# A change to a kernel

A Trainium2 kernel in Tile. Each change is traced through the code before it is run; then its result is given, and at the end why.

## The inputs

From the reference program:

~~~python
D_MODEL = 2048
BATCH = 1
SEQ = 256
DEPTH = 2
N_MIXERS = 2
N_HGRN_LAYERS = (DEPTH + N_MIXERS - 1) // N_MIXERS
N_NSA_LAYERS = DEPTH // N_MIXERS
RMS_EPS = 1e-6
HGRN_HEAD_DIM = 128
HGRN_HEADS = D_MODEL // HGRN_HEAD_DIM
HGRN_WIDTH = HGRN_HEADS * HGRN_HEAD_DIM
HGRN_CHUNK = 64
NSA_HEAD_DIM = 128
NSA_HEADS = D_MODEL // NSA_HEAD_DIM
NSA_KV_GROUPS = 4
NSA_HPG = NSA_HEADS // NSA_KV_GROUPS
NSA_WIDTH = NSA_HEADS * NSA_HEAD_DIM
NSA_KV_WIDTH = NSA_KV_GROUPS * NSA_HEAD_DIM
N_BRANCH = 3
CMP_BLOCK = 32
CMP_STRIDE = 16
SEL_BLOCK = 64
N_SELECT = 16
WINDOW = 512
PHI_HIDDEN = 128
Q_BLOCK = 32
NSA_PROJ_SIZES = (NSA_WIDTH,) + (NSA_KV_WIDTH,) * 6 + (NSA_HEADS * N_BRANCH, NSA_WIDTH)
NSA_PROJ = sum(NSA_PROJ_SIZES)
NUM_BUCKETS = 32
MAX_DISTANCE = 128
NEG_INF = -1e30
FORCE_SCORE = 1e9
kernel_name = "hybrid_hgrn2_nsa_interleaved"
_first_inputs = setup_inputs
_narrow_inputs = setup_inputs
~~~

The reference program's inputs, by name, type and shape:

~~~text
x: float32 [1, 256, 2048]
norm_gains: float32 [2, 2048]
final_gain: float32 [2048]
rel_bias: float32 [32, 16]
hgrn_lb: float32 [3, 2048]
hgrn_w_in: float32 [1, 2048, 8192]
hgrn_head_gain: float32 [1, 128]
hgrn_w_out: float32 [1, 2048, 2048]
nsa_w_in: float32 [1, 2048, 7216]
nsa_pe_k: float32 [1, 32, 128]
nsa_pe_v: float32 [1, 32, 128]
nsa_phi_k_w1: float32 [1, 4096, 128]
nsa_phi_k_b1: float32 [1, 128]
nsa_phi_k_w2: float32 [1, 128, 128]
nsa_phi_v_w1: float32 [1, 4096, 128]
nsa_phi_v_b1: float32 [1, 128]
nsa_phi_v_w2: float32 [1, 128, 128]
nsa_w_out: float32 [1, 2048, 2048]
~~~

## The kernel

This version passes the check below. Parts that the changes do not touch are left out, as marked.

~~~python
from contextlib import ExitStack
import concourse.bass as bass
import concourse.tile as tile
from concourse import mybir
from concourse._compat import with_exitstack
from concourse.masks import make_identity
F32 = mybir.dt.float32
F32R = mybir.dt.float32r
I32 = mybir.dt.int32
U32 = mybir.dt.uint32
AF = mybir.ActivationFunctionType
ALU = mybir.AluOpType
AX = mybir.AxisListType
P = 128
D = 2048
S = 256
KT = D // P
NH = 16
HD = 128
G = 4
EPS = 1e-6
NEG = -1e30
PIECE = 1024
RAW_BUFS = 6
SPLIT_BUFS = 4
LOAD_AHEAD = 8
SPLIT_AHEAD = 4
BIAS_BUFS = 2
SILU_SLOT = (2, 1, 2, 0)
CMP_BLOCK = 32
CMP_STRIDE = 16
NCMP = (S - CMP_BLOCK) // CMP_STRIDE + 1
QSCALE = HD ** -0.5
BUCKETS = 32
T5_LO = [0, 1, 2, 3, 4, 5, 6, 7, 8, 9, 10, 11, 12, 13, 14, 15]
T5_LO += [min(n for n in range(16, 129) if n ** 16 >= 16 ** 16 * 8 ** k) for k in range(16)]
C_Q, C_KC, C_VC, C_KS, C_VS, C_KW, C_VW, C_GATE, C_Z = 0, 2048, 2560, 3072, 3584, 4096, 4608, 5120, 5168
@with_exitstack
def kernel_body(ctx: ExitStack, tc: tile.TileContext, x, norm_gains, final_gain, rel_bias,
# ... lines 40 to 45 left out
    const = ctx.enter_context(tc.tile_pool(name="const", bufs=1))
    dram = ctx.enter_context(tc.tile_pool(name="dram", bufs=1, space=bass.MemoryType.DRAM))
    raws = ctx.enter_context(tc.tile_pool(name="raws", bufs=RAW_BUFS))
    splits = ctx.enter_context(tc.tile_pool(name="splits", bufs=SPLIT_BUFS))
    psm = ctx.enter_context(tc.tile_pool(name="psm", bufs=4, space=bass.MemoryType.PSUM))
    psa = ctx.enter_context(tc.tile_pool(name="psa", bufs=4, space=bass.MemoryType.PSUM))
    ypool = ctx.enter_context(tc.tile_pool(name="ypool", bufs=1))
    ctx.enter_context(tc.manual_schedule())
    def main_bank():
        return psm.tile([P, 512], F32, tag="main", name="mainps")
    def aux_bank():
        return psa.tile([P, 512], F32, tag="aux", name="auxps")
    gn = const.tile([32, P], F32, name="gn")
    nc.scalar.dma_start(gn, norm_gains.rearrange("a (h d) -> (a h) d", d=P))
    ident = const.tile([P, P], F32, name="ident")
    make_identity(nc, ident)
    nc.scalar.activation(ident[:, 0:1], ident[:, 0:1], AF.Identity)
    mhalf = const.tile([P, 8], F32, name="mhalf")
    nc.gpsimd.memset(mhalf, -0.5)
    def rstd_of(dst, ssq, n):
        nc.gpsimd.tensor_scalar(dst, ssq, 1.0 / n, EPS, op0=ALU.mult, op1=ALU.add)
        nc.gpsimd.tensor_tensor(dst, dst, mhalf[:, :dst.shape[-1]], op=ALU.pow)
    def bcast_rows(dst, scaled, rstd):
        yield
        tp = aux_bank()
        for tt in range(2):
            nc.tensor.transpose(tp[:, tt * P:(tt + 1) * P], rstd[:, tt:tt + 1].to_broadcast([P, P]), ident)
        yield
        nc.vector.tensor_copy(dst, tp[:, :S])
        nc.vector.tensor_scalar(scaled, tp[:, :S], QSCALE, None, op0=ALU.mult)
# ... lines 76 to 79 left out
    def per_piece(ncols):
        return max(1, PIECE // ncols)
    def add_own(load, fn, done=None):
        plan.append((dict(load=load, fn=fn, done=done, before=None), None, bool(done)))
    def add_chunk(w, c0, ncols, kind, src, done=None, before=None, late=False, extra=None, cuts=None):
        n = max(1, PIECE // ncols)
        if cuts is None:
            cuts = [list(range(k, min(k + n, KT))) for k in range(0, KT, n)]
        ch = dict(w=w, c0=c0, n=ncols, kind=kind, src=src, done=done, before=before, late=late)
        for i, kts in enumerate(cuts):
            plan.append((ch, kts, i == len(cuts) - 1))
            for more in (extra or {}).get(i, ()):
                more()
    def emit_load(i):
        ch, kts, _ = plan[i]
        raw = raws.tile([P, PIECE], F32, tag="raw", name="raw")
        if ch is None or "load" in ch:
            (kts if ch is None else ch["load"])(raw)
            return raw
        n = ch["n"]
        nc.sync.dma_start(raw[:, :len(kts) * n].rearrange("p (k c) -> p k c", c=n),
                          ch["w"][kts[0] * P:(kts[-1] + 1) * P, ch["c0"]:ch["c0"] + n]
                          .rearrange("(k p) c -> p k c", p=P))
        return raw
    def emit_hi(i):
        ch, kts, _ = plan[i]
        raw = loaded.pop(i)
        if ch is None:
            return None
        m = PIECE if kts is None else len(kts) * ch["n"]
        hi = splits.tile([P, PIECE], F32R, tag="hi", name="hi")
        nc.scalar.copy(hi[:, :m], raw[:, :m])
        return raw, hi
    def emit_lo(i):
        ch, kts, _ = plan[i]
        if ch is None:
            return
        m = PIECE if kts is None else len(kts) * ch["n"]
        raw, hi = parts[i]
        lo = splits.tile([P, PIECE], F32R, tag="lo", name="lo")
        nc.vector.tensor_sub(lo[:, :m], raw[:, :m], hi[:, :m].bitcast(F32))
        if kts is None:
            parts[i] = hi, lo
            return
        parts[i] = [t[:, :m].rearrange("p (k c) -> p k c", c=ch["n"]) for t in (hi, lo)]
    def mm3(dst, ah, al, bh, bl, first, last):
        for n, (a, b) in enumerate(((ah, bh), (ah, bl), (al, bh))):
            nc.tensor.matmul(dst, a, b, start=first and n == 0, stop=last and n == 2, skip_group_check=True)
    def emit_products(i, between=None):
        ch, kts, last = plan[i]
# ... lines 130 to 144 left out
        def feature_major(k, hv, lv):
            for f in range(n // P):
                fs = slice(f * P, (f + 1) * P)
                mm3(ch["ps"][f // 2][:, (f % 2) * S:(f % 2 + 1) * S], hv[:, fs], lv[:, fs],
                    ah[:, k, :], al[:, k, :], k == 0 and f % 2 == 0, k == KT - 1)
        def token_major(k, hv, lv, tts):
            for tt in tts:
                ts = slice(tt * P, (tt + 1) * P)
                mm3(ch["ps"][tt], ah[:, k, ts], al[:, k, ts], hv, lv, k == 0 and (tt == 0 or not ch["one"]),
                    k == KT - 1)
# ... lines 155 to 163 left out
        for j, k in enumerate(kts):
# ... lines 165 to 168 left out
            if j == 0 and between:
                between()
    def run(gen, delay=0):
        def late():
            for _ in range(2 * delay):
                yield
            yield from gen
        steps.append(late())
    def advance():
        for g in list(steps):
            try:
                next(g)
            except StopIteration:
                steps.remove(g)
    def drain():
        while steps:
            advance()
    def beyond(i, ahead):
        while ahead > 0 and i < len(plan):
            ahead -= plan[i][0] is not None
            i += 1
        return i
    def prefetch(i, ahead):
        n = len(plan)
        while state["hi"] < beyond(i, ahead):
            parts[state["hi"]] = emit_hi(state["hi"])
            state["hi"] += 1
        while state["lo"] < beyond(i, ahead - 1):
            emit_lo(state["lo"])
            state["lo"] += 1
        while state["load"] < min(n, i + LOAD_AHEAD, state["lo"] + RAW_BUFS):
            loaded[state["load"]] = emit_load(state["load"])
            state["load"] += 1
    def start_piece(i):
        while state["hi"] <= min(i, len(plan) - 1):
            j = state["hi"]
            ch, kts, _ = plan[j]
            if ch and ch["before"]:
                ch["before"](kts)
            prefetch(j, 1)
            while state["lo"] <= j:
                emit_lo(state["lo"])
                state["lo"] += 1
            prefetch(j, 0)
    def flush():
        start_piece(2)
        finished = None
        for i, (ch, kts, last) in enumerate(plan):
            starting = ch is not None and ch["before"]
            if ch is not None:
                if finished:
                    finished()
                    finished = None
                advance()
            if not starting:
                prefetch(i, SPLIT_AHEAD)
            if ch is None:
                continue
            emit_products(i, (lambda: start_piece(i + 3)) if starting else None)
            if last and ch["done"]:
                finished = lambda ch=ch: ch["done"](ch.get("ps"))
            advance()
    x1_dram = dram.tile([S, D], F32, name="x1_dram")
    brev_dram = dram.tile([P, NH, 384], F32, name="brev_dram")
    ctxs = {n: ExitStack() for n in ("xg", "start")}
    xgp = ctxs["xg"].enter_context(tc.tile_pool(name="xgp", bufs=1))
    xh = xgp.tile([P, KT, S], F32R, name="xh")
    xl = xgp.tile([P, KT, S], F32R, name="xl")
    yh = ypool.tile([P, KT, S], F32R, name="yh")
    yl = ypool.tile([P, KT, S], F32R, name="yl")
    rstd0 = const.tile([P, 2], F32, name="rstd0")
    rstd1 = const.tile([P, 2], F32, name="rstd1")
    rbc = const.tile([P, S], F32, name="rbc")
    rbcq = const.tile([P, S], F32, name="rbcq")
    pcol = const.tile([P, 2, P], F32, name="pcol")
    gcol = const.tile([P, 32], F32, name="gcol")
    lb = const.tile([P, NH], F32, name="lb")
    oml = const.tile([P, NH], F32, name="oml")
    masks = const.tile([P, 6, 32], U32, name="masks")
    rowmask = const.tile([P, 1], F32, name="rowmask")
    rb2 = rbc[:, None, :].to_broadcast([P, 2, S])
    rbq2 = rbcq[:, None, :].to_broadcast([P, 2, S])
    pair = lambda ap: ap.rearrange("p (a t) -> p a t", a=2)
    hgain = pcol[:, 0, 48:49]
    sp = ctxs["start"].enter_context(tc.tile_pool(name="start", bufs=1))
    xt = sp.tile([P, 2, D], F32, name="xt")
    ssqp = sp.tile([P, 2, 4], F32, name="ssqp")
    ssq = sp.tile([P, 2], F32, name="ssq")
    junk = sp.tile([P, 512], F32, name="junk")
    def load_x(c):
        cs = slice(c * 256, (c + 1) * 256)
        nc.sync.dma_start(xt[:, :, cs], x_rows[:, cs].rearrange("(t p) c -> p t c", p=P))
    def split_x(kts):
        if kts[0] % 2:
            return
        c = kts[0] // 2
        tp = aux_bank()
        for i in range(2):
            for tt in range(2):
                k = 2 * c + i
                nc.tensor.transpose(tp[:, i * S + tt * P:i * S + (tt + 1) * P], xt[:, tt, k * P:(k + 1) * P], ident)
        for i in range(2):
            k = 2 * c + i
            nc.scalar.activation(xh[:, k, :], tp[:, i * S:(i + 1) * S], AF.Identity, scale=gcol[:, k:k + 1])
        for i in range(2):
            k = 2 * c + i
            nc.vector.scalar_tensor_tensor(xl[:, k, :], tp[:, i * S:(i + 1) * S], gcol[:, k:k + 1],
                                           xh[:, k, :].bitcast(F32), op0=ALU.mult, op1=ALU.subtract)
    def norm_x():
        for _ in range(3):
            yield
        for c in range(4):
            for tt in range(2):
                nc.scalar.activation(junk, xt[:, tt, c * 512:(c + 1) * 512], AF.Square,
                                     accum_out=ssqp[:, tt, c:c + 1])
                yield
                yield
        nc.vector.reduce_sum(ssq, ssqp, axis=AX.X)
        rstd_of(rstd0, ssq, D)
    prow = sp.tile([P, 2, P], F32, name="prow")
    brev = const.tile([NH, 384], F32, name="brev")
    rb = sp.tile([BUCKETS, NH], F32, name="rb")
    def setup():
        si = sp.tile([P, 32], I32, name="si")
        ti = sp.tile([P, 32], I32, name="ti")
        nc.gpsimd.iota(si, pattern=[[0, 32]], base=0, channel_multiplier=1)
        nc.gpsimd.iota(ti, pattern=[[1, 32]], base=0, channel_multiplier=0)
        pidx = sp.tile([P, 1], F32, name="pidx")
        nc.gpsimd.iota(pidx, pattern=[[0, 1]], base=0, channel_multiplier=1, allow_small_or_imprecise_dtypes=True)
        thr = sp.tile([P, 7, 32], F32, name="thr")
        for l in range(7):
            nc.gpsimd.memset(thr[:, l], float(2 ** l // 2))
        bk = sp.tile([BUCKETS, 256], F32, name="bk")
        for b in range(BUCKETS):
            n0, n1 = T5_LO[b], (T5_LO[b + 1] if b + 1 < BUCKETS else 256)
            nc.gpsimd.memset(bk[:, 256 - n1:256 - n0], float(b))
        nc.gpsimd.memset(brev[:, 256:], NEG)
        for _ in range(6):
            yield
        nc.vector.tensor_scalar(si, si, 31, None, op0=ALU.bitwise_and)
        xi = sp.tile([P, 32], I32, name="xi")
        nc.vector.tensor_tensor(xi, si, ti, op=ALU.bitwise_xor)
        nc.vector.tensor_scalar(rowmask, pidx, float(CMP_BLOCK - 1), None, op0=ALU.is_ge)
        oneh = sp.tile([BUCKETS, 256], F32, name="oneh")
        nc.vector.tensor_scalar(oneh, bk, pidx[:BUCKETS], None, op0=ALU.is_equal)
        gt = sp.tile([P, 32], F32, name="gt")
        nc.vector.tensor_tensor(gt, ti, si, op=ALU.is_ge)
        xf = sp.tile([P, 32], F32, name="xf")
        nc.gpsimd.tensor_copy(xf, xi)
        yield
        yield
        cg = sp.tile([P, 7, 32], F32, name="cg")
        nc.vector.tensor_tensor(cg, xf[:, None, :].to_broadcast([P, 7, 32]), thr, op=ALU.is_ge)
        nc.vector.tensor_mul(cg, cg, gt[:, None, :].to_broadcast([P, 7, 32]))
        mf = sp.tile([P, 6, 32], F32, name="mf")
        nc.vector.tensor_sub(mf, cg[:, 0:6], cg[:, 1:7])
        nc.gpsimd.tensor_copy(masks, mf)
        yield
        yield
        yield
        pp = aux_bank()
        for i in range(2):
            nc.tensor.transpose(pp[:, i * P:(i + 1) * P], prow[:, i, :], ident)
        nc.tensor.matmul(pp[:NH, 256:512], rb, oneh, start=True, stop=True)
        yield
        nc.vector.tensor_copy(pcol.rearrange("p a b -> p (a b)"), pp[:, :2 * P])
        nc.vector.tensor_copy(brev[:, :256], pp[:NH, 256:512])
        yield
        lb3 = pcol[:, 0, 0:48].rearrange("p (a h) -> p a h", a=3)
        lbm = sp.tile([P, NH], F32, name="lbm")
        lbe = sp.tile([P, 3, NH], F32, name="lbe")
        nc.vector.tensor_max(lbm, lb3[:, 0], lb3[:, 1])
        nc.vector.tensor_max(lbm, lbm, lb3[:, 2])
        nc.vector.tensor_sub(lbe, lb3, lbm[:, None, :].to_broadcast([P, 3, NH]))
        yield
        nc.scalar.activation(lbe, lbe, AF.Exp)
        lbs = sp.tile([P, NH], F32, name="lbs")
        yield
        nc.vector.tensor_add(lbs, lbe[:, 0], lbe[:, 1])
        nc.vector.tensor_add(lbs, lbs, lbe[:, 2])
        nc.vector.reciprocal(lbs, lbs)
        nc.vector.tensor_mul(lb, lbe[:, 0], lbs)
        nc.vector.tensor_scalar(oml, lb, -1.0, 1.0, op0=ALU.mult, op1=ALU.add)
    def store_bias():
        for i in range(4):
            hs = slice(4 * i, 4 * i + 4)
            nc.gpsimd.dma_start(brev_dram[:, hs].rearrange("p h j -> h p j"),
                                brev[hs, None, :].to_broadcast([4, P, 384]))
            for _ in range(4):
                yield
    HG = {}
    def f_of(s, ps):
        for a in range(2):
            HG["F", a] = HG["pool"].tile([P, 512], F32, tag=f"Fg{a}", name="Fg")
            HG["K", a] = HG["pool"].tile([P, 512], F32, tag=f"Kg{a}", name="Kg")
            nc.vector.tensor_mul(pair(HG["K", a]), pair(ps[a]), rb2)
        yield
        yield
        for a in range(2):
            nc.scalar.activation(HG["F", a], HG["K", a], AF.Sigmoid)
            nc.scalar.activation(HG["K", a], HG["K", a], AF.Sigmoid, scale=-1.0)
            yield
            yield
        for a in range(2):
            Fg, Kg = HG["F", a], HG["K", a]
            for h in range(2):
                hs = slice(h * S, (h + 1) * S)
                c = 4 * s + 2 * a + h
                nc.vector.tensor_scalar(Fg[:, hs], Fg[:, hs], oml[:, c:c + 1], lb[:, c:c + 1],
                                        op0=ALU.mult, op1=ALU.add)
                nc.vector.tensor_scalar(Kg[:, hs], Kg[:, hs], oml[:, c:c + 1], None, op0=ALU.mult)
            yield
            yield
    def q_done(ps):
        for a in range(2):
            QQ = HG["pool"].tile([P, 2, 512], F32, tag=f"QQ{a}", name="QQ")
            nc.vector.tensor_mul(pair(QQ[:, 0]), pair(ps[a]), rbq2)
            HG["Q", a] = QQ
    def v_done(ps):
        vt = HG["pool"].tile([P, 2, 512], F32, tag="vt", name="vt")
        for tt in range(2):
            nc.scalar.activation(vt[:, tt], ps[tt], AF.Copy, scale=rstd0[:, tt:tt + 1])
        HG["v"] = vt
    def z_done(ps):
        sz = HG["pool"].tile([P, 2, 512], F32, tag="sz", name="sz")
        for tt in range(2):
            nc.scalar.activation(sz[:, tt], ps[tt], AF.Silu, scale=rstd0[:, tt:tt + 1])
        HG["z"] = sz
    def scores_of(a):
        Fg, Kg, QQ = HG["F", a], HG["K", a], HG["Q", a]
        ST, S32 = HG["ST", a], HG["S32", a]
        nc.vector.tensor_mul(QQ[:, 1], QQ[:, 0], Fg)
        TT = HG["pool"].tile([P, 512], F32, tag="TT", name="TT")
        T, off = Fg, 0
        yield
        bank = [aux_bank(), aux_bank(), None]
        lev = [b.rearrange("p (l j t) -> p l j t", l=4, j=4) for b in bank[:2]]
        for l, h in enumerate((1, 2, 4, 8, 16, 32, 64, 128)):
            if h <= 16:
                i0, i1 = (0, 2) if l == 0 else (l + 1, l + 2)
                dst = lev[i0 // 4]
                q0 = 0 if l == 0 else 1
                for j in range(4):
                    for b in range(4):
                        cs = slice(j * P + 32 * b, j * P + 32 * b + 32)
                        nc.tensor.matmul(dst[32 * b:32 * b + 32, i0 % 4:(i1 - 1) % 4 + 1, j, :], Kg[:, cs],
                                         QQ[:, q0:2, cs], start=True, stop=True, tile_position=(0, 32 * b))
            elif h == 32:
                for j in range(4):
                    for b in (0, 2):
                        c = j * P + 32 * b
                        nc.tensor.matmul(lev[1][32 * b:32 * b + 32, 2, j, :], Kg[:, c:c + 32],
                                         QQ[:, 1, c + 32:c + 64], start=True, stop=True, tile_position=(0, 32 * b))
            elif h == 64:
                bank[2] = aux_bank()
                for j in range(4):
                    nc.tensor.matmul(bank[2][0:64, j * 64:j * 64 + 64], Kg[:, j * P:j * P + 64],
                                     QQ[:, 1, j * P + 64:j * P + 128], start=True, stop=True)
            else:
                for hh in range(2):
                    nc.tensor.matmul(bank[2][:, 256 + hh * P:256 + (hh + 1) * P], Kg[:, hh * S:hh * S + P],
                                     QQ[:, 1, hh * S + P:(hh + 1) * S], start=True, stop=True)
            yield
            if h < 128:
                n = 512 // (2 * h)
                Tv = T.rearrange("p (n two) -> p n two", two=2)
                Qv = QQ[:, 1].rearrange("p (n two h) -> p n two h", two=2, h=h)
                Kv = Kg.rearrange("p (n two h) -> p n two h", two=2, h=h)
                nc.vector.tensor_mul(Qv[:, :, 1], Qv[:, :, 1], Tv[:, :, 0:1].to_broadcast([P, n, h]))
                nc.vector.tensor_mul(Kv[:, :, 0], Kv[:, :, 0], Tv[:, :, 1:2].to_broadcast([P, n, h]))
                if h < 64:
                    Tn = TT[:, off:off + n]
                    off += n
                    nc.vector.tensor_mul(Tn, Tv[:, :, 0], Tv[:, :, 1])
                    T = Tn
            if h == 8:
                for i in range(4):
                    nc.vector.copy_predicated(S32, masks[:, i, None, :].to_broadcast([P, 4, 32]), lev[0][:, i])
            elif h == 32:
                for i in range(4, 6):
                    nc.vector.copy_predicated(S32, masks[:, i, None, :].to_broadcast([P, 4, 32]), lev[1][:, i - 4])
                for b in (0, 2):
                    rs = slice(32 * b, 32 * b + 32)
                    nc.scalar.copy(ST[rs, :, 0:3:2, 32 * b + 32:32 * b + 64],
                                   lev[1][rs, 2].rearrange("p (h t) c -> p h t c", h=2))
                for b in range(4):
                    rs = slice(32 * b, 32 * b + 32)
                    nc.gpsimd.tensor_copy(ST[rs, :, 0:3:2, rs], S32[rs].rearrange("p (h t) c -> p h t c", h=2))
            elif h == 128:
                nc.scalar.copy(ST[0:64, :, 0:3:2, 64:128],
                               bank[2][0:64, 0:256].rearrange("p (h t c) -> p h t c", h=2, t=2))
                nc.vector.tensor_copy(ST[:, :, 1, :], bank[2][:, 256:512].rearrange("p (h c) -> p h c", h=2))
            yield
    def mix_of(s, a):
        hg = HG["pool"]
        ST, vt, sz = HG["ST", a], HG["v"], HG["z"]
        yield
        o = aux_bank()
        ov = o.rearrange("p (t h d) -> p t h d", t=2, h=2)
        for hh in range(2):
            vs = [vt[:, tt, (2 * a + hh) * P:(2 * a + hh + 1) * P] for tt in range(2)]
            nc.tensor.matmul(ov[:, 0, hh], ST[:, hh, 0], vs[0], start=True, stop=True)
            nc.tensor.matmul(ov[:, 1, hh], ST[:, hh, 1], vs[0], start=True, stop=False)
            nc.tensor.matmul(ov[:, 1, hh], ST[:, hh, 2], vs[1], start=False, stop=True)
        yield
        oss = hg.tile([P, 4], F32, tag="oss", name="oss")
        rs = hg.tile([P, 4], F32, tag="rs", name="rs")
        y = hg.tile([P, 2, 2, P], F32, tag=f"y{a}", name="y")
        for tt in range(2):
            for hh in range(2):
                nc.scalar.activation(y[:, tt, hh], ov[:, tt, hh], AF.Square,
                                     accum_out=oss[:, 2 * tt + hh:2 * tt + hh + 1])
        rstd_of(rs, oss, HD)
        yield
        yield
        for tt in range(2):
            for hh in range(2):
                nc.vector.scalar_tensor_tensor(y[:, tt, hh], ov[:, tt, hh], rs[:, 2 * tt + hh:2 * tt + hh + 1],
                                               sz[:, tt, (2 * a + hh) * P:(2 * a + hh + 1) * P],
                                               op0=ALU.mult, op1=ALU.mult)
        yield
        yield
        yield
        yt = aux_bank()
        for hh in range(2):
            for tt in range(2):
                nc.tensor.transpose(yt[:, hh * S + tt * P:hh * S + (tt + 1) * P], y[:, tt, hh], ident)
        yield
        us = slice(4 * s + 2 * a, 4 * s + 2 * a + 2)
        dh, dl = (t[:, us].rearrange("p h t -> p (h t)") for t in (yh, yl))
        nc.scalar.activation(dh, yt, AF.Identity, scale=hgain)
        yield
        nc.vector.scalar_tensor_tensor(dl, yt, hgain, dh.bitcast(F32), op0=ALU.mult, op1=ALU.subtract)
    def open_hg():
        drain()
        ctxs.pop("start").close()
        ctxs["hg"] = ExitStack()
        HG["pool"] = ctxs["hg"].enter_context(tc.tile_pool(name="hg", bufs=1))
        for a in range(2):
            HG["ST", a] = HG["pool"].tile([P, 2, 3, P], F32, name=f"ST{a}")
            nc.gpsimd.memset(HG["ST", a], 0.0)
            HG["S32", a] = HG["pool"].tile([P, 4, 32], F32, name=f"S32{a}")
            nc.gpsimd.memset(HG["S32", a], 0.0)
    X = (xh, xl)
    for s in range(4):
        def on_f(ps, s=s):
            if s == 0:
                open_hg()
            if s == 0:
                run(bcast_rows(rbc, rbcq, rstd0))
                run(store_bias(), 8)
            run(f_of(s, ps), 1 if s == 0 else 0)
        def on_q(ps):
            q_done(ps)
            run(scores_of(0))
            run(scores_of(1), 7)
        def on_z(ps, s=s):
            z_done(ps)
            run(mix_of(s, 0))
            run(mix_of(s, 1), 1)
        add_chunk(w_in1, 2048 + 512 * s, 512, "t", X, on_f, before=split_x if s == 0 else None,
                  cuts=[[0], [1]] + [[k, k + 1] for k in range(2, KT, 2)] if s == 0 else None)
        add_chunk(w_in1, 512 * s, 512, "t", X, on_q)
        add_chunk(w_in1, 4096 + 512 * s, 512, "n", X, v_done)
        add_chunk(w_in1, 6144 + 512 * s, 512, "n", X, on_z)
    ssq1 = const.tile([P, 2, 4], F32, name="ssq1")
    ssum = const.tile([P, 2], F32, name="ssum")
    tok = lambda ap, c0, n: ap[:, c0:c0 + n].rearrange("(t p) c -> p t c", p=P)
    res = {}
    def residual(name, ap, c0, n):
        return lambda: plan.append((None, residual_load(name, ap, c0, n), False))
    def residual_load(name, ap, c0, n):
        def load(raw):
            res[name] = raw[:, :2 * n].rearrange("p (t c) -> p t c", t=2)
            nc.sync.dma_start(res[name], tok(ap, c0, n))
        return load
    def x1_of(c, ps):
        x1p, xr = ctxs["x1p"], res["x", c]
        x1 = x1p.tile([P, 2, 512], F32, tag="x1", name="x1")
        sq = x1p.tile([P, 512], F32, tag="sq", name="sq")
        for tt in range(2):
            nc.vector.tensor_add(x1[:, tt], ps[tt], xr[:, tt])
        nc.gpsimd.dma_start(tok(x1_dram, 512 * c, 512), x1)
        yield
        tps = []
        for h in range(2):
            tp = aux_bank()
            tps.append(tp)
            for i in range(2):
                for tt in range(2):
                    c0 = (2 * h + i) * P
                    nc.tensor.transpose(tp[:, i * S + tt * P:i * S + (tt + 1) * P], x1[:, tt, c0:c0 + P], ident)
        yield
        ks = [4 * c + i for i in range(4)]
        srcs = [tps[i // 2][:, (i % 2) * S:(i % 2 + 1) * S] for i in range(4)]
        for k, src in zip(ks, srcs):
            nc.scalar.activation(xh[:, k, :], src, AF.Identity, scale=gcol[:, 16 + k:17 + k])
        yield
        for k, src in zip(ks, srcs):
            nc.vector.scalar_tensor_tensor(xl[:, k, :], src, gcol[:, 16 + k:17 + k], xh[:, k, :].bitcast(F32),
                                           op0=ALU.mult, op1=ALU.subtract)
        yield
        for tt in range(2):
            nc.scalar.activation(sq, x1[:, tt], AF.Square, accum_out=ssq1[:, tt, c:c + 1])
        if c == 3:
            yield
            yield
            nc.vector.reduce_sum(ssum, ssq1, axis=AX.X)
            rstd_of(rstd1, ssum, D)
            yield
            yield
            yield from bcast_rows(rbc, rbcq, rstd1)
    def on_x1(c):
        def done(ps):
            if c == 0:
                drain()
                ctxs.pop("hg").close()
                ctxs["x1c"] = ExitStack()
                ctxs["x1p"] = ctxs["x1c"].enter_context(tc.tile_pool(name="x1p", bufs=2))
            run(x1_of(c, ps))
        return done
    for c in range(4):
        add_chunk(w_out1, 512 * c, 512, "n", (yh, yl), on_x1(c),
                  extra={1: [residual(("x", c - 1), x_rows, 512 * (c - 1), 512)]} if c else None)
    NS = {}
    def open_ns():
        drain()
        ctxs.pop("x1p")
        ctxs.pop("x1c").close()
        ctxs["ns"] = ExitStack()
        NS["p2"] = ctxs["ns"].enter_context(tc.tile_pool(name="ns", bufs=2))
        n1 = ctxs["ns"].enter_context(tc.tile_pool(name="ns1", bufs=1))
        for name, shape in (("K", [P, G, 536]), ("Vs", [P, 2, 512]), ("Vw", [P, 2, 512])):
            NS[name] = [n1.tile(shape, F32R, name=name + part) for part in "hl"]
        NS["gate"] = n1.tile([P, 2, NH, 3], F32, name="gate")
        NS["one"] = n1.tile([P, 1], F32, name="one")
        nc.gpsimd.memset(NS["one"], 1.0)
        scratch = NS["p2"].tile([P, 816], F32, tag="L", name="scratch", bufs=1)
        NS["w2k"], NS["w2v"] = scratch[:, 0:P], scratch[:, P:2 * P]
        NS["abs"] = scratch[:66, 256:512]
        NS["hid"], NS["gelu"] = (scratch[:, c0:c0 + 64].rearrange("p (g n) -> p g n", g=G) for c0 in (512, 576))
        NS["bia"] = scratch[:, 640:641]
        nc.gpsimd.memset(NS["hid"][:, :, NCMP:], 0.0)
        for name, shape in (("Vc", [P, 512]), ("pc", [P, 2, 2, P])):
            NS[name] = n1.tile(shape, F32R, name=name)
            nc.gpsimd.memset(NS[name].bitcast(F32), 0.0)
        nc.gpsimd.dma_start(NS["w2k"], phi_k_w2[0])
        nc.gpsimd.dma_start(NS["w2v"], phi_v_w2[0])
    def kc_done(name, *args):
        def done(ps):
            if name == "kc":
                open_ns()
            kz = [NS["p2"].tile([P, 2, S], F32, tag="zs", name="kz") for _ in range(2)]
            for j in range(2):
                nc.vector.tensor_mul(kz[j], pair(ps[j]), rb2)
            run(compress(name, kz, *args))
        return done
    def compress(name, kz, pe0):
        ns = NS["p2"]
        kh = ns.tile([P, 66 * 16], F32R, tag="ot", name="kh")
        kl = ns.tile([P, 66 * 16], F32R, tag="ot", name="kl")
        pe = pcol[:, 1, pe0:pe0 + 32]
        srcs = [(slice(512 * j, 512 * j + 512), kz[j].rearrange("p a t -> p (a t)")) for j in range(2)]
        srcs.append((slice(1024, 1056), pe))
        yield
        for cs, src in srcs:
            nc.scalar.copy(kh[:, cs], src)
        yield
        yield
        for cs, src in srcs:
            nc.vector.tensor_sub(kl[:, cs], src, kh[:, cs].bitcast(F32))
        NS[name] = [t.rearrange("p (m q) -> p m q", q=16) for t in (kh, kl)]
    def compress_products(name, i):
        def products(wh, wl):
            if i == 0:
                NS[name, "ps"] = aux_bank()
            kh, kl = NS[name]
            wh, wl = (t.rearrange("p (a q c) -> p a q c", a=2, q=4) for t in (wh, wl))
            for q in range(4):
                mm3(NS[name, "ps"][:66, :256], kh[:, :, 4 * i + q], kl[:, :, 4 * i + q], wh[:, :, q, :], wl[:, :, q, :],
                    i == 0 and q == 0, i == 3 and q == 3)
        return products
    def phi(name, b1, finish):
        ab = NS[name, "ps"]
        abs_, hid_all, bia = NS["abs"], NS["hid"], NS["bia"]
        hid, t1 = hid_all[:, :, :NCMP], NS["gelu"][:, :, :NCMP]
        nc.scalar.copy(abs_, ab[:66, :256])
        yield
        abt = aux_bank()
        for a in range(2):
            nc.tensor.transpose(abt[:, a * 66:(a + 1) * 66], abs_[:, a * P:(a + 1) * P], ident[:66, :66])
        yield
        nc.vector.tensor_add(bia, b1, abt[:, 64:65])
        nc.vector.tensor_add(bia, bia, abt[:, 66 + 65:66 + 66])
        av = abt[:, 0:64].rearrange("p (g m) -> p g m", g=G)
        bv = abt[:, 66:130].rearrange("p (g m) -> p g m", g=G)
        nc.vector.tensor_scalar(hid, av[:, :, :NCMP], bia, None, op0=ALU.add)
        nc.vector.tensor_add(hid, hid, bv[:, :, 1:])
        nc.vector.tensor_mul(t1, hid, hid)
        nc.vector.tensor_scalar(t1, t1, 0.044715, 1.0, op0=ALU.mult, op1=ALU.add)
        nc.vector.tensor_mul(t1, t1, hid)
        yield
        yield
        nc.scalar.activation(t1, t1, AF.Sigmoid, scale=1.5957691216057308)
        yield
        yield
        nc.vector.tensor_mul(hid, hid, t1)
        yield
        cp = aux_bank()
        finish(cp, hid_all)
    def split_of(src, hi, lo, col=None):
        for s_, h in zip(src, hi):
            if col is None:
                nc.scalar.copy(h, s_)
            else:
                nc.scalar.activation(h, s_, AF.Copy, scale=col[0])
                col = col[1:] + col[:1]
        yield
        yield
        for s_, h, l in zip(src, hi, lo):
            if col is None:
                nc.vector.tensor_sub(l, s_, h.bitcast(F32))
            else:
                nc.vector.scalar_tensor_tensor(l, s_, col[0], h.bitcast(F32), op0=ALU.mult, op1=ALU.subtract)
                col = col[1:] + col[:1]
    def finish_k(cp, hid):
        n = NCMP + 1
        nc.tensor.matmul(cp[:, :G * n], NS["w2k"], hid.rearrange("p g n -> p (g n)"), start=True, stop=True)
        cp = cp[:, :G * n].rearrange("p (g n) -> p g n", g=G)
        run(split_of([cp, cp[:, :, 0:8]], *([t[:, :, 264:280], t[:, :, 0:8]] for t in NS["K"])))
    def finish_v(cp, hid):
        for g in range(G):
            nc.tensor.matmul(cp[:NCMP, g * P:(g + 1) * P], hid[:, g, :NCMP], NS["w2v"], start=True, stop=True)
        v, cp = NS["Vc"], cp[:NCMP]
        nc.scalar.copy(v[0:NCMP], cp)
        nc.scalar.copy(v[32:32 + NCMP], cp)
        nc.vector.tensor_sub(v[64:64 + NCMP], cp, v[0:NCMP].bitcast(F32))
    def k_done(off):
        def done(ps):
            ks = [NS["p2"].tile([P, 2, S], F32, tag="zs", name="ks") for _ in range(2)]
            for j in range(2):
                nc.vector.tensor_mul(ks[j], pair(ps[j]), rb2)
            run(split_of(ks, *([t[:, 2 * j:2 * j + 2, off:off + 256] for j in range(2)] for t in NS["K"])))
        return done
    def vs_done(ps):
        run(split_of(ps, *([t[:, tt] for tt in range(2)] for t in NS["Vs"]),
                     [rstd1[:, tt:tt + 1] for tt in range(2)]))
    def vw_done(j):
        n = 280 if j == 0 else 232
        def done(ps):
            gate = NS["gate"]
            run(split_of([p[:, :n] for p in ps], *([t[:, tt, 280 * j:280 * j + n] for tt in range(2)] for t in NS["Vw"]),
                         [rstd1[:, tt:tt + 1] for tt in range(2)]))
            if j == 1:
                for tt in range(2):
                    nc.scalar.activation(gate[:, tt].rearrange("p h c -> p (h c)"), ps[tt][:, 232:280], AF.Sigmoid,
                                         scale=rstd1[:, tt:tt + 1])
                NS["bias"] = {}
                for a in range(2):
                    get_bias(0, a)
                nc.vector.tensor_scalar(gate[:, 0, :, 0], gate[:, 0, :, 0], rowmask, None, op0=ALU.mult)
        return done
    def q_done1(g):
        def done(ps):
            qs = [NS["p2"].tile([P, 2, S], F32, tag="zs", name="qs") for _ in range(2)]
            for a in range(2):
                nc.vector.tensor_mul(qs[a], pair(ps[a]), rbq2)
                run(q_split(g, a, qs[a]), 1 + 2 * a)
            if g == 0:
                for n in range(G):
                    run(attend(n), 12 * n + 2)
        return done
    def q_split(g, a, q):
        NS["q", g, a] = [NS["p2"].tile([P, 2, S], F32R, tag="q" + part, name="q" + part, bufs=3) for part in "hl"]
        yield from split_of([q], *([t] for t in NS["q", g, a]))
    def get_bias(g, a):
        b = NS["p2"].tile([P, 2, S], F32, tag="bias", name="bias", bufs=BIAS_BUFS)
        src = brev_dram[:, 4 * g + 2 * a:4 * g + 2 * a + 2, :]
        nc.gpsimd.dma_start(b, bass.AP(tensor=src.tensor, offset=src.offset + HD - 1,
                                       ap=[[NH * 384 - 1, P], [384, 2], [1, S]]))
        NS["bias"][a] = b
    def attend(g):
# ... lines 751 to 754 left out
        def logits(h):
            b0, b1, b2 = aux_bank(), aux_bank(), aux_bank()
            ks = [t[:, g] for t in NS["K"]]
            first = [bass.AP(tensor=k.tensor, offset=k.offset, ap=[list(k.ap[0]), [280, 2], [1, 136]]) for k in ks]
            for tt, dst, (kh, kl) in ((0, b0[:, 0:272], first), (1, b1[:, 0:272], [k[:, 8:280] for k in ks]),
                                      (1, b2[:, 0:256], [k[:, 280:536] for k in ks])):
                qh, ql = (t[:, h % 2, tt * P:(tt + 1) * P] for t in NS["q", g, h // 2])
                mm3(dst, qh, ql, kh, kl, True, True)
            l = ns.tile([P, 816], F32, tag="L", name="L", bufs=1)
            mx = ns.tile([P, 6], F32, tag="mx", name="mx")
            sm = ns.tile([P, 6], F32, tag="sm", name="sm")
# ... lines 766 to 774 left out
        def biased(h):
            l, sm, prt, mx = L[h]
            for i, lg, b, dst in prt:
                nc.vector.tensor_tensor_reduce(out=dst, in0=lg, in1=b, op0=ALU.add, op1=ALU.max, scale=1.0,
                                               scalar=-3e38, accum_out=mx[:, i:i + 1])
            nc.vector.tensor_scalar(mx, mx, -1.0, None, op0=ALU.mult)
        def exps(h):
            l, sm, prt, mx = L[h]
            for i, lg, b, dst in prt:
                nc.scalar.activation(dst, dst, AF.Exp, bias=mx[:, i:i + 1], accum_out=sm[:, i:i + 1])
        def weigh(h):
            l, sm, prt, _ = L[h]
            sm3 = sm.rearrange("p (t c) -> p t c", t=2)
            nc.vector.reciprocal(sm, sm)
            nc.vector.tensor_mul(sm3, sm3, gate[:, :, 4 * g + h, :])
            for i, lg, b, dst in prt:
                if i in (4, 5):
                    nc.scalar.activation(dst, dst, AF.Copy, scale=sm[:, i:i + 1])
                else:
                    nc.vector.tensor_scalar(dst, dst, sm[:, i:i + 1], None, op0=ALU.mult)
        def transposes(h):
            l, _, _, _ = L.pop(h)
            a, hh = h // 2, h % 2
            if hh == 0:
                pT[a] = [ns.tile([P, 6, 2, P], F32R, tag="p" + part, name="p" + part, bufs=1) for part in "hl"]
            t1, t2 = aux_bank(), aux_bank()
            for i, c0 in enumerate((0, 128, 304, 432)):
                nc.tensor.transpose(t1[:, i * P:(i + 1) * P], l[:, c0:c0 + P], ident)
            for i, c0 in enumerate((560, 688)):
                nc.tensor.transpose(t2[:, i * P:(i + 1) * P], l[:, c0:c0 + P], ident)
            nc.tensor.transpose(t2[:47, 256:384], l[:, 256:303], ident)
            L["t", h] = t1, t2
        def evacuate(h):
            t1, t2 = L.pop(("t", h))
            a, hh = h // 2, h % 2
            ph, pl = pT[a]
            srcs = ((t1.rearrange("p (a t) -> p a t", a=4), slice(0, 4)),
                    (t2[:, 0:256].rearrange("p (a t) -> p a t", a=2), slice(4, 6)))
            pc = NS["pc"][:, hh]
            for t, ks in srcs:
                nc.scalar.copy(ph[:, ks, hh, :], t)
            for tt in range(2):
                nc.scalar.copy(pc[64:64 + NCMP, tt], t2[32 * tt:32 * tt + NCMP, 256:384])
            for t, ks in srcs:
                nc.vector.tensor_sub(pl[:, ks, hh, :], t, ph[:, ks, hh, :].bitcast(F32))
            nc.vector.tensor_copy(pc[0:NCMP], pc[64:64 + NCMP].bitcast(F32))
            for tt in range(2):
                nc.vector.tensor_sub(pc[32:32 + NCMP, tt], t2[32 * tt:32 * tt + NCMP, 256:384],
                                     pc[64:64 + NCMP, tt].bitcast(F32))
        def values(a, half):
            if half == 0:
                pT["o"] = aux_bank()
                if a == 0:
                    ot = ns.tile([P, 66 * 16], F32, tag="ot", name="ot")
# ... lines 829 to 834 left out
            for n, (v, st, i) in enumerate(blocks):
                mm3(dst, *(t[:, st, gs] for t in v), *(t[:, i].rearrange("p h t -> p (h t)") for t in pT[a]),
                    half == 0 and n == 0, False)
            nc.tensor.matmul(dst, Vc[:79, gs], NS["pc"][:79, :, half], start=False, stop=True, skip_group_check=True)
        def values_out(a):
            o = pT["o"]
            nc.scalar.copy(pT["ot"][:, 2 * a:2 * a + 2], o.rearrange("p (t h c) -> p h t c", t=2, h=2))
        turns = {}
        def at(slot, after, f, *a):
            turns.setdefault(2 * slot + after, []).append((f, a))
        for h in range(4):
            at(3 * h, 1, logits, h)
# ... lines 847 to 862 left out
    def z_done1(g):
        def done(ps):
            run(gated(g, ps, NS.pop(("o", g))))
        return done
    def gated(g, ps, ov):
        ks = [slice(4 * g + 2 * a, 4 * g + 2 * a + 2) for a in range(2)]
        zs = [NS["p2"].tile([P, 2, S], F32, tag="zs", name="zs") for _ in range(2)]
# ... lines 870 to 890 left out
    def w1_piece(name, w1, i, b1, finish):
        wv = w1[0].rearrange("(a q d) c -> d a q c", a=2, d=P)
        def load(raw):
            rv = raw.rearrange("p (a q c) -> p a q c", a=2, q=4)
            for a in range(2):
                nc.sync.dma_start(rv[:, a], wv[:, a, 4 * i:4 * i + 4])
        def done(_):
            run(phi(name, b1, finish))
        return lambda: add_own(load, compress_products(name, i), done if i == 3 else None)
    kw1 = lambda i: w1_piece("kc", phi_k_w1, i, pcol[:, 0, 49:50], finish_k)
# ... lines 901 to 915 left out
    FN = {}
    def open_fin():
        drain()
        ctxs.pop("ns").close()
        ctxs.pop("xg").close()
        ctxs["fin"] = ExitStack()
        fin = ctxs["fin"].enter_context(tc.tile_pool(name="fin", bufs=1))
        for name, shape in (("x2", [P, 2, D]), ("fg", [P, D]), ("ssq", [P, 2, 4]), ("ss", [P, 2]), ("ms", [P, 2, 3]),
                            ("sq", [P, 512])):
            FN[name] = fin.tile(shape, F32, name="fin_" + name)
        nc.gpsimd.dma_start(FN["fg"], bass.AP(tensor=final_gain.tensor, offset=final_gain.offset,
                                              ap=[[0, P], [1, D]]))
    def x2_of(c, c0, n, ps):
        x2 = FN["x2"][:, :, c0:c0 + n]
        for tt in range(2):
            nc.vector.tensor_add(x2[:, tt], ps[tt], res["x1", c][:, tt])
        yield
        for tt in range(2):
            nc.scalar.activation(FN["sq"][:, :n], x2[:, tt], AF.Square, accum_out=FN["ssq"][:, tt, c:c + 1])
        yield
        for tt in range(2):
            nc.vector.tensor_mul(x2[:, tt], x2[:, tt], FN["fg"][:, c0:c0 + n])
        if c == 3:
            mean_so_far()
    def x2_done(c, c0, n):
        def done(ps):
            if c == 0:
                open_fin()
            run(x2_of(c, c0, n, ps))
        return done
    def finish(tt, ps):
# ... lines 947 to 959 left out
    def mean_so_far():
        for tt in range(2):
            nc.vector.reduce_sum(FN["ss"][:, tt:tt + 1], FN["ssq"][:, tt], axis=AX.X)
            nc.vector.tensor_scalar(FN["ms"][:, tt, 0:1], FN["ss"][:, tt:tt + 1], 1.0 / D, EPS, op0=ALU.mult, op1=ALU.add)
# ... lines 964 to 982 left out
    state["load"] = RAW_BUFS
    gp = aux_bank()
    nc.tensor.transpose(gp[:, :32], gn, ident[:32, :32])
    nc.vector.tensor_copy(gcol, gp[:, :32])
    start_piece(0)
    for i in range(10):
        nc.tensor.transpose(gp[:, 256:256 + P], ident, ident)
    run(setup())
    run(norm_x())
    flush()
    drain()
    ctxs.pop("fin").close()
_INS = ['x', 'norm_gains', 'final_gain', 'rel_bias', 'hgrn_lb', 'hgrn_w_in', 'hgrn_head_gain', 'hgrn_w_out',
        'nsa_w_in', 'nsa_pe_k', 'nsa_pe_v', 'nsa_phi_k_w1', 'nsa_phi_k_b1', 'nsa_phi_k_w2',
        'nsa_phi_v_w1', 'nsa_phi_v_b1', 'nsa_phi_v_w2', 'nsa_w_out']
_OUTS = [((1, 256, 2048), 'float32')]
def kernel(**inputs):
# ... lines 1000 to 1006 left out
    for name in _INS:
        a = _np.ascontiguousarray(inputs[name])
        arrays[f"in_{name}_dram"] = a
        args.append(nc.dram_tensor(f"in_{name}_dram", a.shape, _mybir.dt.from_np(a.dtype), kind="ExternalInput").ap())
    for i, (shape, dtype) in enumerate(_OUTS):
        dt = _mybir.dt.from_np(_np.dtype(dtype))
        args.append(nc.dram_tensor(f"out_{i}_dram", shape, dt, kind="ExternalOutput").ap())
# ... lines 1014 to 1019 left out
~~~

## The check

Each version is built for the chip and then run in the instruction-level simulator with its race detector on. The run must end, and the outputs must be finite and agree with the reference within bounds. A version can fail by a data race, a semaphore race, a deadlock, NaN or inf, wrong values, a read of memory that it has not written, or a refusal by the build. The simulator fills memory that was never written with NaN and refuses most reads of bytes that still belong to an earlier tile. Tile gives a tile its slot at its first write; tiles of one tag take their slots in the order in which the code first writes them, while other ready work may be reordered; a deadlock over slots is found when the kernel is built. The race detector takes semaphore waits and drains, with what follows from them, as order. Queue order serves between TensorE's matmuls and transposes, except in the row-tile case below; on another engine it does not order a compute instruction's write after an earlier compute instruction's read, whatever the distance. It also counts as data races, when nothing orders them, two engines on one PSUM bank and 32-partition quadrant, reads included; two matmuls from different row tiles of one tiling mode into one bank and quadrant; and two Pool instructions in which different Q7 cores both read or both write the same 16 partitions, the cores being counted from each operand's start partition. A wait on an engine's compute instruction covers its earlier compute instructions. Most reads of SBUF or PSUM bytes last written under another tensor's name are refused, padding included.

## Change 1, to the kernel above

~~~diff
--- before.py
+++ after.py
@@ -398,14 +398,15 @@
         Fg, Kg, QQ = HG["F", a], HG["K", a], HG["Q", a]
         ST, S32 = HG["ST", a], HG["S32", a]
         nc.vector.tensor_mul(QQ[:, 1], QQ[:, 0], Fg)
-        TT = HG["pool"].tile([P, 512], F32, tag="TT", name="TT")
+        TT = HG["pool"].tile([P, 512], F32, tag=f"TT{a}", name="TT")
         T, off = Fg, 0
         yield
-        bank = [aux_bank(), aux_bank(), None]
-        lev = [b.rearrange("p (l j t) -> p l j t", l=4, j=4) for b in bank[:2]]
+        lev = []
         for l, h in enumerate((1, 2, 4, 8, 16, 32, 64, 128)):
             if h <= 16:
                 i0, i1 = (0, 2) if l == 0 else (l + 1, l + 2)
+                if h in (1, 8):
+                    lev.append(aux_bank().rearrange("p (l j t) -> p l j t", l=4, j=4))
                 dst = lev[i0 // 4]
                 q0 = 0 if l == 0 else 1
                 for j in range(4):
@@ -420,13 +421,13 @@
                         nc.tensor.matmul(lev[1][32 * b:32 * b + 32, 2, j, :], Kg[:, c:c + 32],
                                          QQ[:, 1, c + 32:c + 64], start=True, stop=True, tile_position=(0, 32 * b))
             elif h == 64:
-                bank[2] = aux_bank()
+                far = aux_bank()
                 for j in range(4):
-                    nc.tensor.matmul(bank[2][0:64, j * 64:j * 64 + 64], Kg[:, j * P:j * P + 64],
+                    nc.tensor.matmul(far[0:64, j * 64:j * 64 + 64], Kg[:, j * P:j * P + 64],
                                      QQ[:, 1, j * P + 64:j * P + 128], start=True, stop=True)
             else:
                 for hh in range(2):
-                    nc.tensor.matmul(bank[2][:, 256 + hh * P:256 + (hh + 1) * P], Kg[:, hh * S:hh * S + P],
+                    nc.tensor.matmul(far[:, 256 + hh * P:256 + (hh + 1) * P], Kg[:, hh * S:hh * S + P],
                                      QQ[:, 1, hh * S + P:(hh + 1) * S], start=True, stop=True)
             yield
             if h < 128:
@@ -441,7 +442,7 @@
                     off += n
                     nc.vector.tensor_mul(Tn, Tv[:, :, 0], Tv[:, :, 1])
                     T = Tn
-            if h == 8:
+            if h == 4:
                 for i in range(4):
                     nc.vector.copy_predicated(S32, masks[:, i, None, :].to_broadcast([P, 4, 32]), lev[0][:, i])
             elif h == 32:
@@ -456,8 +457,8 @@
                     nc.gpsimd.tensor_copy(ST[rs, :, 0:3:2, rs], S32[rs].rearrange("p (h t) c -> p h t c", h=2))
             elif h == 128:
                 nc.scalar.copy(ST[0:64, :, 0:3:2, 64:128],
-                               bank[2][0:64, 0:256].rearrange("p (h t c) -> p h t c", h=2, t=2))
-                nc.vector.tensor_copy(ST[:, :, 1, :], bank[2][:, 256:512].rearrange("p (h c) -> p h c", h=2))
+                               far[0:64, 0:256].rearrange("p (h t c) -> p h t c", h=2, t=2))
+                nc.vector.tensor_copy(ST[:, :, 1, :], far[:, 256:512].rearrange("p (h c) -> p h c", h=2))
             yield
     def mix_of(s, a):
         hg = HG["pool"]
@@ -521,7 +522,7 @@
         def on_q(ps):
             q_done(ps)
             run(scores_of(0))
-            run(scores_of(1), 7)
+            run(scores_of(1))
         def on_z(ps, s=s):
             z_done(ps)
             run(mix_of(s, 0))
~~~

### Trace

**Step 1. The hunks.**
- Hunk 1a: `TT` goes from one shared tag `"TT"` to `f"TT{a}"`. The `hg` pool (bufs=1) then holds two [128,512] F32 buffers.
- Hunk 1b: the `bank` list goes. `lev` starts empty and gets an `aux_bank()` at h=1 and another at h=8 (tag `"aux"`, 4 PSUM banks).
- Hunk 2: `bank[2]` becomes the local `far`, first written at h=64 and again at h=128.
- Hunk 3: four `copy_predicated` reads of `lev[0]` move from h=8 to h=4.
- Hunk 4: the final two copies read `far`.
- Hunk 5: `run(scores_of(1), 7)` loses its delay, so the generators for a=0 and a=1 run in lockstep.

**Step 2. TT.** Each generator writes slices of 256, 128, 64, 32, 16 and 8 elements for h=1 to 32, which is 504 of 512. With a shared slot, lockstep would write a=1's `Tn` while a=0's `T` still had reads ahead. The tag `f"TT{a}"` separates them. In the next s, a new `TT0` takes the slot of the old one, whose last read was at h=64 one s earlier, long past in program order. Growth is 2 KiB per partition. The visible pools in this phase are raws 24 KiB, splits 32, xh/xl 32, yh/yl 32, `hg` about 39 and a few KiB of constants: roughly 166 KiB against about 208 usable. The total is not near the limit.

**Step 3. Indexing of lev.**
- h=1: l=0, i0=0, i1=2, `lev[0]`, levels 0:2. `lev` has just received its first entry.
- h=2: i0=2, `lev[0]`, level 2:3.
- h=4: i0=3, `lev[0]`, level 3:4.
- h=8: l=3, i0=4, `i0 // 4` = 1. The append at h=8 precedes `dst = lev[i0 // 4]`, so entry 1 exists.
- h=16: i0=5, `lev[1]`, level 1:2.
- h=32: `lev[1]` level 2, rows of b=0 and b=2 only.

No index runs past the list, and the dropped name `bank` has no use left in the printed lines of this generator.

**Step 4. Does the moved `copy_predicated` read before its data is written?** It reads `lev[0][:, i]` for i=0..3. Levels 0 and 1 come from h=1, 2 from h=2 and 3 from h=4. Each is written for four j and four 32-partition blocks, so all 128 partitions and 512 columns are filled. The matmuls of h=4 stand before the yield; the reads stand after it, and Tile tracks that dependency with a semaphore. i=4 and 5 still read `lev[1]` levels 0 and 1 at h=32, written at h=8 and h=16. No element is read unwritten.

**Step 5. Does S32 get overwritten early?** The write now comes four advances sooner for each generator. The earlier reader is the Pool copy `ST[rs, :, 0:3:2, rs], S32[rs]` of the previous s, issued at that generator's h=32, far earlier in program order. It touches the same tile, so a Tile wait orders the new write. S32 and ST exist per a, so the lockstep partners do not share them.

**Step 6. Can the four aux slots run out?** Count advances from `on_q`. Advance 1 is the first QQ product. Matmuls for h=1,2,4,8,16,32,64,128 fall on advances 2,4,6,8,10,12,14,16, and the vector work on 3,5,...,17.
- `lev[0]`: first write at 2, last read at 7.
- `lev[1]`: first write at 8, last read at 13.
- `far`: first write at 14, last read at 17.

One bank is live per generator, so two in lockstep. At advance 8, the third and fourth tiles are written after both `lev[0]` tiles were last read in program order. Even strict rotation over four slots gives the fifth tile (`far` of a=0, advance 14) the slot of a tile last read at 7.

**Step 7. Other users of aux at the same time.** Each 512-column chunk after the first has 8 pieces, and `flush` advances twice per piece, giving 16 advances per chunk. `mix_of` of s-1 starts at `on_z`, and its second copy ends near advance 12, inside the F chunk of s. `on_q` comes one further chunk later. `bcast_rows` of s=0 takes its bank at once after `on_f`, a chunk before `on_q`, and `split_x` belongs to the first F chunk. Thus the scores meet no mix bank, and no first write waits on a reader that stands later in the code. That settles deadlock over slots.

**Step 8. Does the earlier a=1 generator read unfinished inputs or disturb its readers?** `HG["F", 1]` and `HG["K", 1]` are finished by `f_of`, which takes about seven advances (nine with its delay at s=0) of the q chunk. `on_q` is called at that chunk's end, and `q_done` makes both QQ tiles before either run. ST1 is written at advances 13 to 17 instead of 27 to 31. Its previous reader, `mix_of(s-1, 1)`, lies in the F chunk before. Its next reader follows `on_z`, about 32 advances after `on_q`. Names and bytes match.

**Step 9. PSUM conflicts in lockstep.** The generators' banks are different live tiles, and the Trainium skill's PSUM page ties collisions to one bank and quadrant. Within a tile, the ScalarE and VectorE reads of `lev[1]` and `far` touch the same bank; Tile serialises same-bank pairs of two engines within a tensor. The level matmuls use `tile_position=(0, 32 * b)`: one row tile, different column tiles, so the row-tile exception does not arise. Each group has `start=True` and `stop=True` with nothing accumulated, so bits cleared by a neighbour change no sum.

**Step 10. far.** It is assigned at h=64 and used at h=128 in the same generator frame, so the two copies cannot mix. Rows 0:64, columns 0:256 come from four 64-column matmuls; all rows of 256:512 come from two 128-column ones. The final copies read exactly those regions.

**Step 11. Pool neighbours.** Lockstep places a=0's four ST copies beside a=1's. They write ST0 and ST1, distinct bytes. For each b the input and output both start at partition 32b, so across s the same core serves the same bytes. `rstd_of`, full-width Pool work, is on other tiles and shares no bytes with these copies; under the rule on Q7 cores that alone would not settle such a pair.

**Step 12. Weighing.** The left-out parts of `emit_products` concern main banks that this diff does not alter. The riskiest access is the earlier read of `lev[0]`, closed by h=4 writing level 3 just before. The slot risk of lockstep is closed by the reads of `lev[0]` at h=4, before `lev[1]` is first written at h=8, which keeps two banks live. No fault emerged; the version is expected to pass.

Verdict before the run: it passes the check (chance of passing: 93 in 100).

### Result

The version passed the check.

## Why change 1 passed

A near version deadlocked:

~~~text
DeadlockException: Deadlock detected!
Tile raw_991 (needed by I-992, InstDMACopy from kernel.py::100) is waiting for a slot of tag 'raw' (without tag= or offset=, a tile's tag is its name) of pool 'raws' (bufs=6); all of that tag's slots are held by raw_741, raw_775, raw_805, raw_835, raw_874, raw_934.
Tile TT_869 (needed by I-929, InstTensorTensor from kernel.py::443) is waiting for a slot of tag 'TT' (without tag= or offset=, a tile's tag is its name) of pool 'hg' (bufs=1); all of that tag's slots are held by TT_867.
[cut]
~~~

From that version to this one:

~~~diff
--- before.py
+++ after.py
@@ -399,5 +399,5 @@
         ST, S32 = HG["ST", a], HG["S32", a]
         nc.vector.tensor_mul(QQ[:, 1], QQ[:, 0], Fg)
-        TT = HG["pool"].tile([P, 512], F32, tag="TT", name="TT")
+        TT = HG["pool"].tile([P, 512], F32, tag=f"TT{a}", name="TT")
         T, off = Fg, 0
         yield
~~~

The place where it could most easily have broken is the slot of `TT`. With `run(scores_of(1))` undelayed, both generators write their first `Tn` on advance 3, while T products of a=0 read `TT` until h=64, on advance 15. `tag=f"TT{a}"` with bufs=1 gives each its own slot.

The near version differs only in `tag="TT"`. Its message says TT_869 waits for a slot of 'TT' held by TT_867. Taken in code order, TT_867 is a=0's and TT_869 a=1's (likely). The write that needs the slot is issued before a=0's later `nc.vector.tensor_mul` reads, and those must finish before the slot is free. Under `tc.manual_schedule()` they likely sit behind it on the same engine, so neither can proceed. raw_991 is likely a knock-on.

The rule is from the message and the stated slot behaviour: a tile takes its slot at first write, and bufs=1 has one. In the kernel before the change the shared tag also stood; the delay of 7 put a=1's first `Tn` on advance 17, after a=0's last read on 15.

PSUM also holds: advances 2 to 7, 8 to 13 and 14 to 17 leave one aux bank live per generator, two of four in lockstep.

On a chip. No chip run of this version is shown, and a pass in the simulator leaves that open.

The trace in hindsight. Step 2 decided it, naming the shared slot and the tag that separates the generators, though it misstates what sharing does: "lockstep would write a=1's `Tn`" is not what happens; the near version's run shows the write waiting for the slot, a deadlock at build.

Step 8 is false in "about seven advances (nine with its delay at s=0)": the yields of `f_of` put its last products on advance 9, or 11 with the delay. Both still fit in the 16-advance q chunk, so its conclusion stands.

Step 5 is false in "four advances sooner for each generator": moving the reads from h=8 to h=4 takes them from advance 9 to 7 for a=0, two sooner, and from 23 to 7 for a=1, whose delay is also gone, sixteen sooner. The Pool copy of the previous s still stands earlier in the code, so its conclusion holds.

The result settles the doubts about slots of `aux` and about space as far as the build and simulator go. Step 12 named the early `lev[0]` read as the riskiest access; the near run points to `TT`.

To carry over. When a change makes two generators run in lockstep under `tc.manual_schedule()`, check every tag they share that has `bufs=1`: where both are on the same engine, the second generator's first write must come after the first one's last read, or the tag needs more slots, or each needs its own tag.
